# A change to a kernel

A Trainium2 kernel in raw Bass. Each change is traced through the code before it is run; then its result is given, and at the end why.

## The inputs

From the reference program:

~~~python
D_MODEL = 1024
BATCH = 1
SEQ = 256
DEPTH = 1
MIX_WIDTH = D_MODEL
RET_HEADS = 4
RET_DK = MIX_WIDTH // (2 * RET_HEADS)
RET_DV = MIX_WIDTH // (2 * RET_HEADS)
RET_WIDTH = RET_HEADS * RET_DV
RET_CHUNK = 128
DIFF_HEADS = 4
DIFF_DQK = MIX_WIDTH // (4 * DIFF_HEADS)
DIFF_DV = 2 * DIFF_DQK
DIFF_WIDTH = DIFF_HEADS * DIFF_DV
Q_BLOCK = 128
IN_SPLITS = [RET_HEADS * RET_DK, RET_HEADS * RET_DK, RET_WIDTH, RET_WIDTH,
             DIFF_HEADS * 2 * DIFF_DQK, DIFF_HEADS * 2 * DIFF_DQK, DIFF_WIDTH]
IN_COLS = sum(IN_SPLITS)
IN_OFFSETS = [int(o) for o in np.cumsum(IN_SPLITS)[:-1]]
PEER_HEADS = 8
PEER_TOPK = 16
N_KEYS = 128
N_EXPERTS = N_KEYS * N_KEYS
PEER_DQ = 256
PEER_TOKEN_BLOCK = 128
RMS_EPS = 1e-6
NEG_INF = -1e30
CHUNK = 64
EPS = 1e-6
A_HEADS = 8
A_DK = 128
A_DV = 128
A_QK = A_HEADS * A_DK
A_V = A_HEADS * A_DV
CONV_W = 4
CONV_CH = 2 * A_QK + A_V
B_HEADS = 8
B_DK = 128
B_DV = 128
B_K = B_HEADS * B_DK
B_V = B_HEADS * B_DV
P_HEADS = 8
P_DKEY = 256
def setup_inputs(seed=0):
    out = dict(first_inputs(seed))
    for name, value in second_inputs(seed + 1).items():
        if name != "x":
            out[name + "_2"] = value
    return out
def setup_inputs(seed=0):
    import zlib
    import numpy as np
    out = dict(_drawn_inputs(seed))
    spreads = {}
    factors = {'diff_lambda': 3.109,
     'a_onorm_2': 35.802,
     'b_lower_bound_2': 5.116,
     'b_onorm_2': 41.431,
     'final_norm_2': 22.877,
     'norm2_2': 13.837}
    for name, (base, spread) in spreads.items():
        noise = np.random.default_rng([zlib.crc32(name.encode()), seed]).standard_normal(out[name].shape)
        drawn = base * np.exp(spread * noise) if base else spread * noise
        out[name] = jnp.asarray(drawn.astype(out[name].dtype))
    for name, factor in factors.items():
        out[name] = (out[name] * factor).astype(out[name].dtype)
    return out
~~~

## The kernel

This version passes the check below. Parts that the changes do not touch are left out, as marked.

~~~python
import itertools
from contextlib import ExitStack
import numpy as np
import concourse.bass as bass
from concourse import mybir
F32 = mybir.dt.float32
F32R = mybir.dt.float32r
U32 = mybir.dt.uint32
ALU = mybir.AluOpType
ACT = mybir.ActivationFunctionType
AX = mybir.AxisListType.X
P = 128
T = 256
NT = 2
D = 1024
NC = D // P
# ... lines 17 to 27 left out
    def wait_ge(self, sem, value):
        if self.met.get(sem, 0) < value:
            self.met[sem] = value
            if self.eng is not None:
                self.eng.wait_ge(sem, value)
# ... lines 33 to 61 left out
def build(nc, d, out):
    ctx = ExitStack()
    with ctx:
# ... lines 65 to 69 left out
        xA = sb("xA", NT * D)[:, :].rearrange("p (t n) -> p t n", t=NT)
        xh = sb("xh", NC * T, F32R)
        xl = sb("xl", NC * T, F32R)
        xn = [z[:, :].rearrange("p (c t) -> p c t", c=NC) for z in (xh, xl)]
# ... lines 74 to 80 left out
        banks = ctx.enter_context(nc.psum_tensor("pb", [P, 8 * 512], F32))
        pb = [banks[:, b * 512:(b + 1) * 512] for b in range(8)]
        sems, count, at = {}, {}, {}
        def up(name, key=None, by=1):
            if name not in sems:
                sems[name] = ctx.enter_context(nc.semaphore(name))
            count[name] = count.get(name, 0) + by
            if key is not None:
                at[key] = (sems[name], count[name])
            return sems[name], by
        def on(key):
            if not counting:
                return at[key]
            return at.get(key, (None, 0))
# ... lines 95 to 99 left out
        ones = cst[:, 3 * P:4 * P]
        masks = [cst[:, (4 + k) * P:(5 + k) * P] for k in range(NLEV)]
        signs = [cst[:, (4 + NLEV + k) * P:(5 + NLEV + k) * P] for k in range(NLEV)]
        gains = {"mix": cols[:, 0:8], "ffn1": cols[:, 8:16], "n1": cols[:, 16:24], "ffn2": cols[:, 24:32]}
        c_lb = cols[:, 32:48].rearrange("p (r h) -> p r h", r=2)
        c_sub, c_aon, c_bon = (cols[:, 48 + k:49 + k] for k in range(3))
# ... lines 106 to 108 left out
        def bc(ap, n):
            return ap.unsqueeze(len(ap.shape)).to_broadcast([*ap.shape, n])
# ... lines 111 to 125 left out
        junk = region(22528, 2048, t=2)
        part_sums = small[:, 432:440].rearrange("p (t i) -> p t i", t=2)
        scale_of = {"mix": small[:, 440:442], "ffn1": small[:, 442:444], "ffn2": small[:, 442:444]}
        FT = region(0, 4096, c=16)
        TK = region(4096, 3072, t=2)
        RD = region(24576, 1024, h=4)
        BI = region(24576 + 1024, 1536, h=4)
        mix = region(8192, 2048, t=2)
# ... lines 134 to 141 left out
        keys = region(28672, 2048, c=16)
# ... lines 143 to 170 left out
        AG = region(14336, 2048, t=2)
# ... lines 172 to 176 left out
        LT, X, XT, Y = (region(o, 2048, g=4).rearrange("p g (s n) -> p g s n", s=4)
# ... lines 178 to 186 left out
        BV = region(16384, 2048, t=2)
        BG = region(18432, 2048, t=2)
        YA = region(14336, 2048, t=2)
        GA = region(0, 2048, t=2)
        GB = region(12288, 2048, t=2)
# ... lines 192 to 212 left out
        ga, gb = region(0, 2048), region(12288, 2048)
        plan = []
        for name, n, whole in (("w_in", 28, 0), ("w_out", 8, 0), ("wq", 16, 0),
                               ("w_in2", 56, 0), ("wa", 4, 1), ("w_in2", 24, 0), ("wa", 4, 1), ("wb", 8, 0), ("w_out2", 8, 0),
                               ("wq2", 16, 0)):
            base = sum(1 for e in plan if e[0] == name)
# ... lines 219 to 225 stand in the diff
        pieces = [(k, half) for k, e in enumerate(plan) if not e[2] for half in range(2)]
        pieces_of = {k: [] for k in range(len(plan))}
        for p, (k, half) in enumerate(pieces):
# ... lines 229 to 232 left out
        for p, (k, _) in enumerate(pieces):
            first_piece.setdefault(plan[k][0], p)
        def by_pool(p):
            name, i, _ = plan[pieces[p][0]]
# ... lines 237 to 245 left out
        for n in range(SLOTS):
            sems[f"w_slot{n}"] = ctx.enter_context(nc.semaphore(f"w_slot{n}"))
# ... lines 248 to 265 left out
        place = {}
        def tensor_program(pq, pe):
            opened, held, uses, kept = [0], {}, [0] * 8, set()
            taken_pieces, taken_blocks = [0], [0]
            def bank(key, b=None):
                while b is None:
                    if opened[0] % 8 not in kept:
                        b = opened[0] % 8
                    opened[0] += 1
                if b in held:
                    pq.wait_ge(*on(("taken", held[b])))
                held[b] = key
                place[key] = b
                uses[b] += 1
                at[("taken", key)] = (bank_taken[b], uses[b])
                return pb[b]
# ... lines 282 to 285 left out
            def full(key):
                return up(f"pe_full{place[key]}", ("full", key))
            def mm3(o, lh, ll, rh, rl, start, stop):
                pe.matmul(o, lh, rl, start=start, stop=False, skip_group_check=True)
                pe.matmul(o, ll, rh, start=False, stop=False, skip_group_check=True)
                return pe.matmul(o, lh, rh, start=False, stop=stop, skip_group_check=True)
            def piece(name):
                p = taken_pieces[0]
                taken_pieces[0] = p + 1
                assert plan[pieces[p][0]][0] == name
                taken_blocks[0] = pieces[p][0] + 1
                pq.wait_ge(*on(("lo", p)))
                return p, *split(p)
            def used(p, key=None):
                if key is None:
                    return up("pe_used", ("used", p))
                step = full(key)
                at[("used", p)] = at[("full", key)]
                return step
# ... lines 305 to 311 left out
            def by_feature(*a):
                for _ in by_feature_pieces(*a):
                    pass
            def by_feature_pieces(key, name, tag, after=None):
                o = bank(key)
                for q in range(4):
                    if q == 1 and after:
                        after()
                    p, hi, lo = piece(name)
                    hi, lo = (z.rearrange("p (c n) -> p c n", c=2) for z in (hi, lo))
                    pq.wait_ge(*on(("taken", (tag, q))))
                    for cc in range(2):
                        c = 2 * q + cc
                        for n in range(2):
                            s = slice(n * P, (n + 1) * P)
                            ins = mm3(o[:, n * T:(n + 1) * T], hi[:, cc, s], lo[:, cc, s], xn[0][:, c, :], xn[1][:, c, :],
# ... lines 328 to 346 stand in the diff
                    k = taken_blocks[0]
# ... lines 348 to 351 left out
                    for t in range(NT):
                        for c in range(4 * half, 4 * half + 4):
                            pq.wait_ge(*on(("taken", (tag, c // 2))))
                            ins = pe.matmul(o[:, t * T:(t + 1) * T], lhs[:, c, t * P:(t + 1) * P], w[:, c % 4, :],
                                            start=c == 0 and t == 0, stop=c == NC - 1, skip_group_check=True)
                    if half == 0:
                        ins.then_inc(*up("pe_whole", ("whole", k)))
# ... lines 359 to 367 stand in the diff
                        ins = pe.transpose(o[:, cc * T + t * P:cc * T + (t + 1) * P], xA[:, t, c * P:(c + 1) * P], ident)
                ins.then_inc(*full((tag, c2)))
# ... lines 370 to 416 left out
            for k, (name, i) in enumerate(first):
# ... lines 418 to 433 left out
                    retained()
# ... lines 435 to 442 stand in the diff
                for c2 in c2s:
                    o = bank(("w_out", c2))
                    for cc in range(2):
                        for t in range(NT):
                            c = 2 * c2 + cc
                            ins = pe.transpose(o[:, cc * T + t * P:cc * T + (t + 1) * P], mix[:, t, c * P:(c + 1) * P], ident)
                    ins.then_inc(*full(("w_out", c2)))
# ... lines 450 to 485 stand in the diff
                    pq.wait_ge(*on(("taken", (wq, i))))
# ... lines 487 to 709 left out
            for q in range(2):
                o = bank(("A10", q))
                pq.wait_ge(*on("carry"))
                for s in range(4):
                    h = 4 * q + s
                    ex = EX[1].rearrange("p (h t n) -> p h t n", h=8, t=2)
# ... lines 716 to 723 stand in the diff
                    pq.wait_ge(*on(("taken", ("lev", NLEV - 1, q))))
# ... lines 725 to 739 left out
            def summed_features(c2):
                o = bank(("w_out2", c2))
                pq.wait_ge(*on(("summed", c2)))
                for cc in range(2):
                    for t in range(NT):
                        c = 2 * c2 + cc
                        ins = pe.transpose(o[:, cc * T + t * P:cc * T + (t + 1) * P], ga[:, t * D + c * P:t * D + (c + 1) * P],
                                           ident)
# ... lines 748 to 775 stand in the diff
            pos, cut, cap = [0], [0], [mixer2]
            def ahead(n):
                pos[0] += n
                while cut[0] < min(pos[0] + PARTS, cap[0]):
                    p = cut[0]
                    aq.wait_ge(*landed(pieces[p][0]))
                    if p >= PARTS:
                        aq.wait_ge(*on(("used", p - PARTS)))
                    ac.activation(split(p)[0], raw(p), ACT.Copy).then_inc(*up("a_hi", ("hi", p)))
                    cut[0] = p + 1
            def full(key):
                return on(("full", key))
            def taken(key):
                return bank_taken[place[key]], 1
            def copy(dst, src, key):
                aq.wait_ge(*full(key))
                ac.activation(dst, src, ACT.Copy).then_inc(*taken(key))
            def half(key, n=2):
                return pb[place[key]][:, :].rearrange("p (c t) -> p c t", c=n)
            def bank4(key):
                return four(pb[place[key]][:, :])
# ... lines 797 to 806 stand in the diff
                for c2 in c2s:
                    aq.wait_ge(*full((tag, c2)))
                    for cc in range(2):
# ... lines 810 to 827 stand in the diff
                mx, sm = (small[:, 24 + 32 * t + 8 * z:32 + 32 * t + 8 * z] for z in range(2))
# ... lines 829 to 833 left out
            def turned(t):
                n = P * (t + 1)
                for h in (0, 2):
                    copy(region(18432 + (4 * t + h) * T, n), pb[place["aT", t, h]][:, 0:n], ("aT", t, h))
# ... lines 838 to 849 stand in the diff
                for q in range(4):
                    ahead(1)
                    if (k, q) == (2, 3):
                        aq.wait_ge(*on("lam_sums"))
                        ac.activation(small[:, 18:20], small[:, 16:18], ACT.Exp).then_inc(*up("a_lam", "lam_exps"))
# ... lines 855 to 862 left out
                    if (k, q) == (11, 3):
                        for t in range(NT):
# ... lines 865 to 882 stand in the diff
# ... lines 883 to 889 left out
                def keyed(i):
                    aq.wait_ge(*on((tag, "rs")))
                    aq.wait_ge(*full(("S", e, i)))
                    for t in range(NT):
                        ins = ac.activation(S[:, t, 2 * i:2 * i + 2, :], bank4(("S", e, i))[:, 2 * t:2 * t + 2, :], ACT.Copy,
                                            scale=scale_of[tag][:, t:t + 1])
# ... lines 896 to 900 left out
                def weighted(k):
# ... lines 902 to 905 left out
                    ac.activation(weight_of[:, k:k + 1], acted[:, k:k + 1], ACT.Copy,
                                  scale=gate[:, k:k + 1]).then_inc(*up("a_weight", ("weight", e, k)))
                    if k >= 4:
                        aq.wait_ge(*on(("weighed", e, k - 4)))
                    aq.wait_ge(*on(("weight", e, k)))
                    ac.activation(diags[:, k % 4, :], ident, ACT.Copy,
                                  scale=weight_of[:, k:k + 1]).then_inc(*up("a_diag", ("diag", e, k)))
# ... lines 913 to 917 left out
                def row_root(t):
# ... lines 919 to 925 stand in the diff
# ... lines 926 to 958 left out
            def scaled_hi(t, c):
                aq.wait_ge(*on(("full", ("wq", 7))))
                aq.wait_ge(*full(("n1", t, c // 2)))
                ac.activation(xn[0][:, c, t * P:(t + 1) * P], pb[place["n1", t, c // 2]][:, c % 2 * P:(c % 2 + 1) * P], ACT.Copy,
                              scale=gains["n1"][:, c:c + 1]).then_inc(*up("a_xh", ("n1", "xh", t, c)))
# ... lines 964 to 970 left out
# ... lines 971 to 988 stand in the diff
                if key[0] == "ya":
# ... lines 990 to 992 left out
            def delta_gates():
# ... lines 994 to 997 left out
                ac.activation(v2(sv["beta"]), abp[:, :, 0:8], ACT.Tanh, scale=0.5).then_inc(*up("a_delta", "beta_tanh"))
# ... lines 999 to 1021 left out
            def conv_tanh(i):
# ... lines 1023 to 1026 left out
                ac.activation(tm, CT[:, 2 * i:2 * i + 2, :], ACT.Tanh, scale=0.5).then_inc(*up("a_conv", ("conv_tanh", i)))
# ... lines 1028 to 1035 left out
            ac.activation(p2, p2, ACT.Exp).then_inc(*up("a_lb", "lb_exps"))
# ... lines 1037 to 1064 stand in the diff
                copy(X[:, g], bank4(("X", 0, g)), ("X", 0, g))
# ... lines 1066 to 1098 left out
            for lev in range(NLEV):
# ... lines 1100 to 1102 left out
                if lev == 4:
                    aq.wait_ge(*on("ends"))
                    ac.activation(EX[1], EX[1], ACT.Exp).then_inc(*up("a_hgrn", "ends_exp"))
            copy(A10[:, 0:4, :], bank4(("A10", 0)), ("A10", 0))
            item()
            for t in range(NT):
                copy(ob4[:, t, 0:4, :], bank4(("OB", t, 0)), ("OB", t, 0))
            item()
# ... lines 1111 to 1126 stand in the diff
            def ahead(n):
                pos[0] += n
                while cut[0] < min(pos[0] + PARTS, cap[0]):
                    p = cut[0]
                    if not by_pool(p):
                        hi, lo = split(p)
                        vq.wait_ge(*on(("hi", p)))
                        ve.tensor_tensor(lo, raw(p), hi.bitcast(F32), ALU.subtract).then_inc(*up("v_lo", ("lo", p)))
                    cut[0] = p + 1
            def full(key):
                return on(("full", key))
            def taken(key):
                return bank_taken[place[key]], 1
            def copy(dst, src, key):
                vq.wait_ge(*full(key))
                ve.tensor_copy(dst, src).then_inc(*taken(key))
            def half(key, n=2):
                return pb[place[key]][:, :].rearrange("p (c t) -> p c t", c=n)
# ... lines 1145 to 1152 left out
            def features_lo(tag, gain, c2s=range(4)):
                for c2 in c2s:
                    vq.wait_ge(*on((tag, "xh", 2 * c2 + 1)))
                    for cc in range(2):
                        c = 2 * c2 + cc
                        ins = ve.scalar_tensor_tensor(xn[1][:, c, :], pb[place[tag, c2]][:, cc * T:(cc + 1) * T], gain(c),
                                                      xn[0][:, c, :].bitcast(F32), ALU.mult, ALU.subtract)
                    ins.then_inc(*taken((tag, c2)))
# ... lines 1161 to 1163 left out
            def head_squares(tag, o, ss, tmp):
                ve.tensor_tensor(tmp, o, o, ALU.mult).then_inc(*up("v_norm", (tag, "sq")))
                vq.wait_ge(*on((tag, "sq")))
                ve.tensor_reduce(ss, tmp, AX, ALU.add).then_inc(*up("v_norm", (tag, "ss")))
                vq.wait_ge(*on((tag, "ss")))
                mean(tag, ss, 1.0 / P)
            def head_scaled(tag, o, ss):
                inverse_root(tag, ss)
# ... lines 1172 to 1180 stand in the diff
                if tag == "mix":
# ... lines 1182 to 1199 stand in the diff
                if c2 == 0:
# ... lines 1201 to 1250 left out
            def turned(t):
                n = P * (t + 1)
                for h in (1, 3):
                    copy(region(18432 + (4 * t + h) * T, n), pb[place["aT", t, h]][:, 0:n], ("aT", t, h))
# ... lines 1255 to 1262 left out
                ve.tensor_tensor(tmp, o, o, ALU.mult).then_inc(*up("v_norm", (key, "sq")))
                vq.wait_ge(*on((key, "sq")))
                ve.tensor_reduce(ss, tmp, AX, ALU.add).then_inc(*up("v_norm", (key, "ss")))
# ... lines 1266 to 1269 left out
                ve.tensor_tensor(o, o, bc(ss, P), ALU.mult).then_inc(*up("v_norm", (key, "normed")))
# ... lines 1271 to 1284 left out
            def gated(t):
                tmp = region(12288 + t * 512, 512)
                vq.wait_ge(*on(("rg", "tanh", t)))
                ve.tensor_scalar(tmp, tmp, 0.5, 0.5, ALU.mult, ALU.add).then_inc(*up("v_gate", ("rg", "half", t)))
                vq.wait_ge(*on(("rg", "half", t)))
                ve.tensor_tensor(tmp, tmp, TK[:, t, 512:1024], ALU.mult).then_inc(*up("v_gate", ("rg", "silu", t)))
                vq.wait_ge(*on(("rg", "silu", t)))
                ve.tensor_tensor(mix[:, t, 0:512], mix[:, t, 0:512], tmp, ALU.mult).then_inc(*up("v_gate", ("mixed", t)))
            def evacuate(k):
                name, i = first[k]
# ... lines 1295 to 1302 stand in the diff
                                     ALU.mult).then_inc(*taken(key))
# ... lines 1304 to 1348 left out
            for t in range(NT):
                ahead(2)
                scaled_rows(("attn", t), head_view(t, 512), small[:, 88 + 4 * t:92 + 4 * t])
# ... lines 1352 to 1358 stand in the diff
                    t, h = divmod(j, 8)
# ... lines 1360 to 1441 left out
                def added(t):
                    for hf in range(2):
                        vq.wait_ge(*on(("y", e, t) if hf == 0 else ("weighed", e, (t + 1) * 8 * K - 1)))
                        xs = xA[:, t, hf * 512:(hf + 1) * 512]
                        ve.tensor_tensor(xs, pb[place["y", e, t, hf]][:, :], xs, ALU.add).then_inc(*taken(("y", e, t, hf)))
                def final_mean(t):
                    key, r = ("fin", e, t), fin_r[:, t:t + 1]
                    vq.wait_ge(*on(("fin_squares", e, t, 1)))
                    ve.tensor_tensor(r, fin_ss[:, t, 0:1], fin_ss[:, t, 1:2], ALU.add).then_inc(*up("v_norm", (key, "sum")))
                    vq.wait_ge(*on((key, "sum")))
                    mean(key, r, 1.0 / D)
                def final(t):
# ... lines 1454 to 1456 left out
                    for hf in range(2):
# ... lines 1458 to 1464 stand in the diff
                for _ in chosen(0):
                    pass
# ... lines 1467 to 1804 left out
            ve.tensor_tensor(Oflat, Oflat, AGf, ALU.mult).then_inc(*up("v_gate", "delta"))
# ... lines 1806 to 1844 left out
            for t in range(NT):
# ... lines 1846 to 1852 stand in the diff
            ve.tensor_tensor(OB, OB, BGf, ALU.mult).then_inc(*up("v_gate", "hgrn"))
            for _ in range(5):
# ... lines 1855 to 1863 stand in the diff
                item()
            for i in range(4):
                vq.wait_ge(*on(("taken", ("ya", i))))
            vq.wait_ge(*on("ga_half"))
# ... lines 1868 to 1887 stand in the diff
            def ahead(n):
                pos[0] += n
                while cut[0] < min(pos[0] + PARTS, cap[0]):
                    p = cut[0]
                    if by_pool(p):
                        hi, lo = split(p)
                        gq.wait_ge(*on(("hi", p)))
                        gp.tensor_tensor(lo, raw(p), hi.bitcast(F32), ALU.subtract).then_inc(*up("g_lo", ("lo", p)))
                    cut[0] = p + 1
            gq.wait_ge(*on(("ld_x", 3)))
# ... lines 1898 to 1965 left out
        for _ in range(2):
# ... lines 1967 to 1976 left out
        def _(eng):
            tensor_program(Lane(eng), nc.tensor)
        @block.scalar
        def _(eng):
            scalar_program(Lane(eng), nc.scalar)
        @block.vector
        def _(eng):
            vector_program(Lane(eng), nc.vector)
        @block.gpsimd
        def _(eng):
            gpsimd_program(Lane(eng), nc.gpsimd)
        @block.sync
        def _(eng):
            sync_program(Lane(eng), nc.sync)
def kernel(**inputs):
# ... lines 1992 to 2001 stand in the diff
        return np.ascontiguousarray(s.reshape(2, 8, P, P).transpose(0, 3, 1, 2)).reshape(2, P, 1024)
# ... lines 2003 to 2008 left out
    main2 = np.concatenate([part[n] for n in ("aq", "ak", "av", "ag", "bf", "bq", "bi", "bg", "ga", "gb")], axis=1)
# ... lines 2010 to 2017 left out
    sk2 = a["sub_keys_2"][0].transpose(1, 0, 2, 3).reshape(16, P, P)
    data = {
# ... lines 2020 to 2030 stand in the diff
# ... lines 2031 to 2040 left out
~~~

## The check

Each version is built for the chip and then run in the instruction-level simulator with its race detector on. The run must end, and the outputs must be finite and agree with the reference within bounds. A version can fail by a data race, a semaphore race, a deadlock, NaN or inf, wrong values, a read of memory that it has not written, or a refusal by the build. The simulator fills memory that was never written with NaN and refuses most reads of bytes that still belong to an earlier tile.

## Change 1, to the kernel above

~~~diff
--- before.py
+++ after.py
@@ -219,7 +219,7 @@
             if name == "w_in":
                 blocks = [*range(16, 24), *range(16), *range(24, 28)]
             elif name in ("w_out", "w_out2"):
-                blocks = [*range(0, 8, 2), *range(1, 8, 2)]
+                blocks = [0, 1, 4, 5, 2, 3, 6, 7]
             else:
                 blocks = [base + i for i in range(n)]
             plan += [(name, b, bool(whole)) for b in blocks]
@@ -328,19 +328,30 @@
                                       c == 0 and n == 0, c == NC - 1)
                     ins.then_inc(*used(p, key if q == 3 else None))
                     yield
+            def pair_pieces(os, key, name, tag, phase):
+                for c in range(4 * phase, 4 * phase + 4):
+                    p, hi, lo = piece(name)
+                    pq.wait_ge(*on(("taken", (tag, c // 2))))
+                    for t in range(NT):
+                        s = slice(t * P, (t + 1) * P)
+                        ins = mm3(os[t], xn[0][:, c, s], xn[1][:, c, s], hi, lo, c == 0, c == NC - 1)
+                        if c == NC - 1 and t == 0:
+                            ins.then_inc(*full((*key, 0)))
+                    ins.then_inc(*used(p, (*key, 1) if c == NC - 1 else None))
+                    if c == 3:
+                        at[("front", key)] = on(("used", p))
+                    yield
+            pairs = {}
             def by_token(key, name, tag):
-                o = bank(key)
-                for q in range(4):
-                    p, hi, lo = piece(name)
-                    hi, lo = (z.rearrange("p (c n) -> p c n", c=2) for z in (hi, lo))
-                    pq.wait_ge(*on(("taken", (tag, q))))
-                    for cc in range(2):
-                        c = 2 * q + cc
-                        for t in range(NT):
-                            s = slice(t * P, (t + 1) * P)
-                            ins = mm3(o[:, t * T:(t + 1) * T], xn[0][:, c, s], xn[1][:, c, s], hi[:, cc, :], lo[:, cc, :],
-                                      c == 0 and t == 0, c == NC - 1)
-                    ins.then_inc(*used(p, key if q == 3 else None))
+                what, i = key
+                key = what, i // 2
+                if i % 2 == 0:
+                    pairs[key] = [bank((*key, t)) for t in range(NT)]
+                    kept.update(place[(*key, t)] for t in range(NT))
+                for _ in pair_pieces(pairs[key], key, name, tag, i % 2):
+                    pass
+                if i % 2:
+                    kept.difference_update(place[(*key, t)] for t in range(NT))
             def by_token_whole(key, name, tag, lhs):
                 o = bank(key)
                 for half in range(2):
@@ -359,9 +370,10 @@
                     else:
                         ins.then_inc(*full(key))
                         at[("whole", k)] = at[("full", key)]
-            def turned(tag, c2, ready):
+            def turned(tag, c2, *ready):
                 o = bank((tag, c2))
-                pq.wait_ge(*on(ready))
+                for key in ready:
+                    pq.wait_ge(*on(key))
                 for cc in range(2):
                     for t in range(NT):
                         c = 2 * c2 + cc
@@ -435,8 +447,8 @@
                 if k in (9, 10):
                     turn_probs(k - 9)
                 if k == 10:
-                    for i in range(2):
-                        pq.wait_ge(*on(("taken", ("rv", i))))
+                    for t in range(NT):
+                        pq.wait_ge(*on(("taken", ("rv", 0, t))))
                     for t in range(NT):
                         retention(t)
             def mixed_features(c2s):
@@ -450,36 +462,31 @@
             pq.wait_ge(*on(("mixed", 0)))
             pq.wait_ge(*on(("mixed", 1)))
             mixed_features((0, 1))
-            for i in range(2):
-                pq.wait_ge(*on(("taken", ("dv", i))))
+            for t in range(NT):
+                pq.wait_ge(*on(("taken", ("dv", 0, t))))
             for t in range(NT):
                 values(t)
-            x1 = []
+            x1 = {}
             for half in range(2):
                 if half:
                     pq.wait_ge(*on(("attended", 0)))
                     pq.wait_ge(*on(("attended", 1)))
                     mixed_features((2, 3))
-                for i in range(4):
+                for i in range(2):
                     if not half:
-                        x1.append(bank(("x1", i)))
-                    for q in range(2 * half, 2 * half + 2):
-                        p, hi, lo = piece("w_out")
-                        hi, lo = (z.rearrange("p (c n) -> p c n", c=2) for z in (hi, lo))
-                        pq.wait_ge(*on(("taken", ("w_out", q))))
-                        for cc in range(2):
-                            c = 2 * q + cc
-                            for t in range(NT):
-                                s = slice(t * P, (t + 1) * P)
-                                ins = mm3(x1[i][:, t * T:(t + 1) * T], xn[0][:, c, s], xn[1][:, c, s], hi[:, cc, :], lo[:, cc, :],
-                                          c == 0 and t == 0, c == NC - 1)
-                        ins.then_inc(*used(p, ("x1", i) if q == 3 else None))
-                    if half and i:
-                        turned(("raw", 1), i - 1, ("taken", ("x1", i - 1)))
+                        x1[i] = [bank(("x1", i, t)) for t in range(NT)]
+                    for n, _ in enumerate(pair_pieces(x1[i], ("x1", i), "w_out", "w_out", half)):
+                        if (half, i, n) == (1, 1, 1):
+                            for c2 in range(2):
+                                turned(("raw", 1), c2, ("taken", ("x1", 0, 0)), ("taken", ("x1", 0, 1)))
             def experts(e, wq):
                 raw = ("raw", e)
+                def turned_last():
+                    x = "x1" if e == 1 else "x3"
+                    for c2 in range(2, 4):
+                        turned(raw, c2, ("taken", (x, 1, 0)), ("taken", (x, 1, 1)))
                 def item(i):
-                    by_feature((wq, i), wq, raw, None if i else lambda: turned(raw, 3, ("taken", ("x1" if e == 1 else "x3", 3))))
+                    by_feature((wq, i), wq, raw, None if i else turned_last)
                 def keyed(i):
                     o = bank(("S", e, i))
                     pq.wait_ge(*on(("keys", e)))
@@ -716,8 +723,9 @@
                     ins = pe.matmul(o[:, s * P:(s + 1) * P], ex[:, h, 0, :], ex[:, h, 1, :], start=True, stop=True)
                 ins.then_inc(*full(("A10", q)))
             item()
-            for i in range(4):
-                pq.wait_ge(*on(("taken", ("bi", i))))
+            for i in range(2):
+                for t in range(NT):
+                    pq.wait_ge(*on(("taken", ("bi", i, t))))
             for t in range(NT):
                 for q in range(2):
                     o = bank(("OB", t, q))
@@ -748,28 +756,21 @@
                 ins.then_inc(*full(("w_out2", c2)))
             for i in range(4):
                 by_token(("yb", i), "wb", "wb")
-                if i >= 2:
-                    summed_features(i - 2)
-            x3 = []
+                if i == 2:
+                    summed_features(0)
+                    summed_features(1)
+            x3 = {}
             for half in range(2):
-                for i in range(4):
+                for i in range(2):
                     if not half:
-                        x3.append(bank(("x3", i)))
-                    for q in range(2 * half, 2 * half + 2):
-                        p, hi, lo = piece("w_out2")
-                        hi, lo = (z.rearrange("p (c n) -> p c n", c=2) for z in (hi, lo))
-                        pq.wait_ge(*on(("taken", ("w_out2", q))))
-                        for cc in range(2):
-                            c = 2 * q + cc
-                            for t in range(NT):
-                                s = slice(t * P, (t + 1) * P)
-                                ins = mm3(x3[i][:, t * T:(t + 1) * T], xn[0][:, c, s], xn[1][:, c, s], hi[:, cc, :], lo[:, cc, :],
-                                          c == 0 and t == 0, c == NC - 1)
-                        ins.then_inc(*used(p, ("x3", i) if q == 3 else None))
-                    if not half and i in (1, 2):
-                        summed_features(i + 1)
-                    if half and i:
-                        turned(("raw", 2), i - 1, ("taken", ("x3", i - 1)))
+                        x3[i] = [bank(("x3", i, t)) for t in range(NT)]
+                    for n, _ in enumerate(pair_pieces(x3[i], ("x3", i), "w_out2", "w_out2", half)):
+                        if (half, i, n) == (0, 1, 0):
+                            summed_features(2)
+                            summed_features(3)
+                        if (half, i, n) == (1, 1, 1):
+                            for c2 in range(2):
+                                turned(("raw", 2), c2, ("taken", ("x3", 0, 0)), ("taken", ("x3", 0, 1)))
             experts(2, "wq2")
             assert taken_pieces[0] == len(pieces)
         def scalar_program(aq, ac):
@@ -797,10 +798,10 @@
             def root(dst, tag):
                 aq.wait_ge(*on((tag, "mean")))
                 ac.activation(dst, dst, ACT.Sqrt).then_inc(*up("a_root", (tag, "root")))
-            def squares(tag, i, ready):
-                aq.wait_ge(*on(ready))
+            def squares(tag, i, ready, n=T):
                 for t in range(NT):
-                    ac.activation(junk[:, t, i * T:(i + 1) * T], xA[:, t, i * T:(i + 1) * T], ACT.Square,
+                    aq.wait_ge(*on(ready[t]))
+                    ac.activation(junk[:, t, i * n:(i + 1) * n], xA[:, t, i * n:(i + 1) * n], ACT.Square,
                                   accum_out=part_sums[:, t, i:i + 1]).then_inc(*up("a_squares", (tag, "squares", i, t)))
             def features_hi(tag, gain, free, c2s=range(4)):
                 aq.wait_ge(*on(free))
@@ -810,18 +811,17 @@
                         c = 2 * c2 + cc
                         ac.activation(xn[0][:, c, :], pb[place[tag, c2]][:, cc * T:(cc + 1) * T], ACT.Copy,
                                       scale=gain(c)).then_inc(*up("a_xh", (tag, "xh", c)))
-            def residual(x, e, n):
-                for i in range(4):
-                    ahead(n)
-                    squares(f"ffn{e}", i, ("taken", (x, i)))
-                    if i:
-                        features_hi(("raw", e), lambda c: gains[f"ffn{e}"][:, c:c + 1], ("taken", (x, i)), (i - 1,))
+            def residual(x, e):
+                ahead(4)
+                squares(f"ffn{e}", 0, [("taken", (x, 0, t)) for t in range(NT)], 512)
+                features_hi(("raw", e), lambda c: gains[f"ffn{e}"][:, c:c + 1], ("taken", (x, 0, 1)), (0, 1))
+                ahead(4)
             for c2 in range(4):
                 features_hi("mix", lambda c: gains["mix"][:, c:c + 1], "ld_cols", (c2,))
                 if c2 == 0:
                     ahead(0)
             for i in range(4):
-                squares("mix", i, ("ld_x", i))
+                squares("mix", i, [("ld_x", i)] * 2)
             root(scale_of["mix"], "mix")
             def exps(t, js):
                 n = P * (t + 1)
@@ -838,12 +838,11 @@
             def evacuate(k):
                 name, i = first[k]
                 dst = first_dst[name]
-                if i == 0 and name in ("rv", "rg", "dv"):
-                    aq.wait_ge(*full((name, i)))
-                    for t in range(NT):
-                        ins = ac.activation(TK[:, t, dst:dst + T], half((name, i))[:, t, :], ACT.Copy,
-                                            scale=scale_of["mix"][:, t:t + 1])
-                    ins.then_inc(*taken((name, i)))
+                if i == 1 and name in ("rv", "rg", "dv"):
+                    key = (name, 0, 0)
+                    aq.wait_ge(*full(key))
+                    ac.activation(TK[:, 0, dst:dst + 512], pb[place[key]][:, :], ACT.Copy,
+                                  scale=scale_of["mix"][:, 0:1]).then_inc(*taken(key))
             for k in range(14):
                 if k:
                     evacuate(k - 1)
@@ -865,18 +864,19 @@
                             root(small[:, 8 + 4 * t:12 + 4 * t], ("ry", t))
                     if (k, q) == (12, 1):
                         for t in range(NT):
-                            aq.wait_ge(*on(("taken", ("rg", 1))))
+                            aq.wait_ge(*on(("taken", ("rg", 0, t))))
                             aq.wait_ge(*on(("ry", t, "normed")))
                             ac.activation(region(12288 + t * 512, 512), TK[:, t, 512:1024], ACT.Tanh,
                                           scale=0.5).then_inc(*up("a_tanh", ("rg", "tanh", t)))
-            features_hi("w_out", lambda c: ones[:, 0:1], ("full", ("dv", 1)), (0, 1))
+            evacuate(13)
+            features_hi("w_out", lambda c: ones[:, 0:1], ("full", ("dv", 0, 1)), (0, 1))
             for t in range(NT):
                 ahead(1)
                 root(small[:, 88 + 4 * t:92 + 4 * t], ("attn", t))
             ahead(6)
             aq.wait_ge(*on("sub_gain"))
-            features_hi("w_out", lambda c: c_sub, ("full", ("dv", 1)), (2, 3))
-            residual("x1", 1, 2)
+            features_hi("w_out", lambda c: c_sub, ("full", ("dv", 0, 1)), (2, 3))
+            residual("x1", 1)
             def experts(e, wq):
                 tag, x = f"ffn{e}", "x1" if e == 1 else "x3"
                 def queried(i):
@@ -919,7 +919,8 @@
                     aq.wait_ge(*on(("row_mean", t)))
                     ac.activation(row_r[:, t, :], row_r[:, t, :], ACT.Sqrt, scale=1.0 / D).then_inc(
                         *up("a_root", ("row_root", t)))
-                features_hi(("raw", e), lambda c: gains[tag][:, c:c + 1], ("taken", (x, 3)), (3,))
+                features_hi(("raw", e), lambda c: gains[tag][:, c:c + 1], ("taken", (x, 1, 1)), (2, 3))
+                squares(tag, 1, [("taken", (x, 1, t)) for t in range(NT)], 512)
                 root(scale_of[tag], tag)
                 item(0)
                 keyed(0)
@@ -971,18 +972,23 @@
             ahead(PARTS - 4)
             def evacuate(key):
                 name, i = key
-                aq.wait_ge(*full(key))
+                if name in ("bf", "bq", "ya"):
+                    aq.wait_ge(*full(key))
                 if name == "bf":
                     ac.activation(BF[:, 2 * i:2 * i + 2, :], half(key), ACT.Tanh, scale=0.5).then_inc(*taken(key))
                 if name == "bq":
                     ac.activation(BQ[:, 2 * i:2 * i + 2, :], half(key), ACT.Tanh, scale=0.5).then_inc(
                         *up("a_bq", ("bq_tanh", i)))
-                if name in ("bi", "ya"):
-                    dst = BV if name == "bi" else YA
-                    ac.activation(dst[:, :, i * T:(i + 1) * T], half(key), ACT.Copy).then_inc(*taken(key))
-                if name in ("bg", "ga", "gb"):
-                    dst = {"bg": BG, "ga": GA, "gb": GB}[name]
-                    ac.activation(dst[:, :, i * T:(i + 1) * T], half(key), ACT.Tanh, scale=0.5).then_inc(*taken(key))
+                if name == "ya":
+                    ac.activation(YA[:, :, i * T:(i + 1) * T], half(key), ACT.Copy).then_inc(*taken(key))
+                for t in range(NT) if i % 2 else ():
+                    key, s = (name, i // 2, t), slice(i // 2 * 512, i // 2 * 512 + 512)
+                    if name == "bi":
+                        copy(BV[:, t, s], pb[place[key]][:, :], key)
+                    if name in ("bg", "ga", "gb"):
+                        dst = {"bg": BG, "ga": GA, "gb": GB}[name]
+                        aq.wait_ge(*full(key))
+                        ac.activation(dst[:, t, s], pb[place[key]][:, :], ACT.Tanh, scale=0.5).then_inc(*taken(key))
             left = iter(fillers)
             def item():
                 key = next(left)
@@ -1037,28 +1043,30 @@
             for _ in gate_steps:
                 pass
             ahead(4)
-            copy(AG[:, :, 0:T], half(("ag", 0)), ("ag", 0))
+            def gate_rows(i):
+                for t in range(NT):
+                    copy(AG[:, t, i * 512:(i + 1) * 512], pb[place["ag", i, t]][:, :], ("ag", i, t))
             for n, (g, t) in enumerate((g, t) for g in range(6) for t in range(NT)):
                 if n % 2 == 0:
                     copy(QK[:, t, 4 * g:4 * g + 4, :], bank4(("qk", g, t)), ("qk", g, t))
             ahead(4)
-            copy(AG[:, :, T:2 * T], half(("ag", 1)), ("ag", 1))
+            gate_rows(0)
             decay_gaps((0, 1))
             ahead(4)
             decay_gaps((2, 3))
-            copy(AG[:, :, 2 * T:3 * T], half(("ag", 2)), ("ag", 2))
             root(nrm, "unit")
             for q in range(4):
                 aq.wait_ge(*on(("taken", ("D", q))))
             ac.activation(DT, DT, ACT.Exp, scale=-1.0).then_inc(*up("a_delta", "D_exp"))
             ahead(4)
-            copy(AG[:, :, 3 * T:4 * T], half(("ag", 3)), ("ag", 3))
+            gate_rows(1)
             for _ in range(EARLY):
                 item()
             for c2 in range(0, 12, 2):
                 copy(CT[:, 2 * c2:2 * c2 + 2, :], half(("back", c2)), ("back", c2))
-            for i in range(4):
-                aq.wait_ge(*on(("taken", ("ag", i))))
+            for i in range(2):
+                for t in range(NT):
+                    aq.wait_ge(*on(("taken", ("ag", i, t))))
             ac.activation(gate_a, AGf, ACT.Tanh, scale=0.5).then_inc(*up("a_tanh", "ag_tanh"))
             item()
             for g in range(4):
@@ -1111,16 +1119,17 @@
             root(small[:, 408:424], "hgrn")
             for _ in range(5):
                 item()
-            features_hi("wb", lambda c: c_bon, ("full", ("gb", 3)))
+            features_hi("wb", lambda c: c_bon, ("full", ("gb", 1, 1)))
             for _ in range(2):
                 item()
-            for i in range(4):
+            for i in range(3):
                 ahead(4)
-            features_hi("w_out2", lambda c: ones[:, 0:1], ("full", ("yb", 3)), (0, 1))
+            features_hi("w_out2", lambda c: ones[:, 0:1], ("front", ("yb", 1)), (0, 1))
             ahead(4)
-            features_hi("w_out2", lambda c: ones[:, 0:1], ("full", ("yb", 3)), (2, 3))
             ahead(4)
-            residual("x3", 2, 2)
+            features_hi("w_out2", lambda c: ones[:, 0:1], ("full", ("yb", 1, 1)), (2, 3))
+            ahead(4)
+            residual("x3", 2)
             experts(2, "wq2")
         def vector_program(vq, ve):
             pos, cut, cap = [0], [0], [mixer2]
@@ -1172,9 +1181,10 @@
                 ve.tensor_tensor(o, o, bc(ss, P), ALU.mult).then_inc(*up("v_norm", (tag, "normed")))
             def row_scale(tag):
                 r = scale_of[tag]
-                for i in range(4):
+                n = 4 if tag == "mix" else 2
+                for i in range(n):
                     vq.wait_ge(*on((tag, "squares", i, 1)))
-                ve.tensor_reduce(r, part_sums, AX, ALU.add).then_inc(*up("v_norm", (tag, "sum")))
+                ve.tensor_reduce(r, part_sums[:, :, 0:n], AX, ALU.add).then_inc(*up("v_norm", (tag, "sum")))
                 vq.wait_ge(*on((tag, "sum")))
                 mean(tag, r, 1.0 / D)
                 inverse_root(tag, r)
@@ -1182,18 +1192,19 @@
                     for t in range(NT):
                         ins = ve.tensor_scalar(diag[:, t, :], ident, r[:, t:t + 1], None, ALU.mult)
                     ins.then_inc(*up("v_scaled", (tag, "diag")))
-            def residual(x, e, n):
+            def residual(x, e):
                 if e == 2:
                     for t in range(NT):
                         vq.wait_ge(*on(("final", 1, t)))
-                for i in range(4):
-                    ahead(n)
-                    xs = xA[:, :, i * T:(i + 1) * T]
-                    vq.wait_ge(*full((x, i)))
-                    ve.tensor_tensor(xs, half((x, i)), xs, ALU.add).then_inc(*taken((x, i)))
-                    if i:
-                        features_lo(("raw", e), lambda c: gains[f"ffn{e}"][:, c:c + 1], (i - 1,))
-                at[(f"ffn{e}", "x", 1)] = on(("taken", (x, 3)))
+                for i in range(2):
+                    ahead(4)
+                    for t in range(NT):
+                        xs = xA[:, t, i * 512:(i + 1) * 512]
+                        vq.wait_ge(*full((x, i, t)))
+                        ve.tensor_tensor(xs, pb[place[x, i, t]][:, :], xs, ALU.add).then_inc(*taken((x, i, t)))
+                    if i == 0:
+                        features_lo(("raw", e), lambda c: gains[f"ffn{e}"][:, c:c + 1], (0, 1))
+                at[(f"ffn{e}", "x", 1)] = on(("taken", (x, 1, 1)))
             vq.wait_ge(*on("ld_cols"))
             for c2 in range(4):
                 features_lo("mix", lambda c: gains["mix"][:, c:c + 1], (c2,))
@@ -1295,8 +1306,10 @@
                 dst = first_dst[name]
                 key = (name, i)
                 if i == 1 and name in ("rv", "rg", "dv"):
+                    key = (name, 0, 1)
                     vq.wait_ge(*full(key))
-                    ve.tensor_tensor(TK[:, :, dst + T:dst + 2 * T], half(key), bc(scale_of["mix"], T), ALU.mult).then_inc(*taken(key))
+                    ve.tensor_scalar(TK[:, 1, dst:dst + 512], pb[place[key]][:, :], scale_of["mix"][:, 1:2], None,
+                                     ALU.mult).then_inc(*taken(key))
                 if name in ("dq", "dk", "rq", "rk"):
                     vq.wait_ge(*full(key))
                     ve.tensor_tensor(FT[:, dst + 2 * i:dst + 2 * i + 2, :], half(key), bm(rows_of, 2),
@@ -1352,7 +1365,7 @@
                 at[("attended", t)] = on((("attn", t), "normed"))
             ahead(4)
             features_lo("w_out", lambda c: c_sub, (2, 3))
-            residual("x1", 1, 2)
+            residual("x1", 1)
             def experts(e, wq):
                 tag = f"ffn{e}"
                 def chosen(j):
@@ -1458,7 +1471,7 @@
                         s = slice(hf * 512, (hf + 1) * 512)
                         ve.scalar_tensor_tensor(xA[:, t, s], xA[:, t, s], r, final_by[:, s], ALU.mult,
                                                 ALU.mult).then_inc(*up("v_final", ("final", e, t, hf)))
-                features_lo(("raw", e), lambda c: gains[tag][:, c:c + 1], (3,))
+                features_lo(("raw", e), lambda c: gains[tag][:, c:c + 1], (2, 3))
                 row_scale(tag)
                 vq.wait_ge(*on((tag, "rs")))
                 ahead(12 - PARTS)
@@ -1846,7 +1859,9 @@
                 for q in range(2):
                     vq.wait_ge(*on(("taken", ("OB", t, q))))
             head_norm("hgrn", OBs, small[:, 408:424], scr.rearrange("p (s n) -> p s n", s=16))
-            vq.wait_ge(*on(("taken", ("bg", 3))))
+            for i in range(2):
+                for t in range(NT):
+                    vq.wait_ge(*on(("taken", ("bg", i, t))))
             ve.tensor_scalar(BGf, BGf, 0.5, 0.5, ALU.mult, ALU.add).then_inc(*up("v_gate", "bg_half"))
             vq.wait_ge(*on("bg_half"))
             vq.wait_ge(*on(("hgrn", "normed")))
@@ -1855,9 +1870,10 @@
                 item()
             flush()
             features_lo("wb", lambda c: c_bon)
-            for i in range(4):
-                vq.wait_ge(*on(("taken", ("gb", i))))
-                vq.wait_ge(*on(("taken", ("ga", i))))
+            for i in range(2):
+                for t in range(NT):
+                    vq.wait_ge(*on(("taken", ("gb", i, t))))
+                    vq.wait_ge(*on(("taken", ("ga", i, t))))
             ve.tensor_scalar(gb, gb, 0.5, 0.5, ALU.mult, ALU.add).then_inc(*up("v_gate", "gb_half"))
             ve.tensor_scalar(ga, ga, 0.5, 0.5, ALU.mult, ALU.add).then_inc(*up("v_gate", "ga_half"))
             for _ in range(2):
@@ -1868,20 +1884,26 @@
             ve.tensor_tensor(ga, ga, region(14336, 2048), ALU.mult).then_inc(*up("v_gate", "ga_ya"))
             vq.wait_ge(*on("gb_half"))
             vq.wait_ge(*on("ga_ya"))
-            for i in range(4):
-                ahead(4)
-                key = ("yb", i)
-                z, z2 = GB[:, :, i * T:(i + 1) * T], GA[:, :, i * T:(i + 1) * T]
-                vq.wait_ge(*full(key))
-                if i == 3:
-                    features_lo("w_out2", lambda c: ones[:, 0:1], (0, 1))
-                ve.tensor_tensor(z, half(key), z, ALU.mult).then_inc(*taken(key))
-                vq.wait_ge(*on(("taken", key)))
-                ve.tensor_tensor(z2, z2, z, ALU.add).then_inc(*up("v_gate", ("summed", i)))
+            def summed(i):
+                for t in range(NT):
+                    key, cs = ("yb", i, t), slice(i * 512, (i + 1) * 512)
+                    z, z2 = GB[:, t, cs], GA[:, t, cs]
+                    vq.wait_ge(*full(key))
+                    ve.tensor_tensor(z, pb[place[key]][:, :], z, ALU.mult).then_inc(*taken(key))
+                    vq.wait_ge(*on(("taken", key)))
+                    ve.tensor_tensor(z2, z2, z, ALU.add).then_inc(*up("v_gate", ("summed", 2 * i + 1)))
+                at[("summed", 2 * i)] = on(("summed", 2 * i + 1))
+            ahead(4)
+            ahead(4)
+            summed(0)
+            ahead(4)
+            features_lo("w_out2", lambda c: ones[:, 0:1], (0, 1))
+            ahead(4)
+            summed(1)
             ahead(4)
             features_lo("w_out2", lambda c: ones[:, 0:1], (2, 3))
             ahead(4)
-            residual("x3", 2, 2)
+            residual("x3", 2)
             experts(2, "wq2")
         def gpsimd_program(gq, gp):
             pos, cut, cap = [0], [0], [mixer2]
@@ -1992,10 +2014,16 @@
     import concourse.bacc as bacc
     from concourse.bass_utils import run_bass_kernel_spmd
     a = {n: np.asarray(v) for n, v in inputs.items()}
-    def weight(w, n):
-        w = w.reshape(NC, P, -1)[:, :, :n * 256].reshape(NC, P, n, 256)
-        w = w.reshape(2, 4, P, n, 256)
-        return np.ascontiguousarray(w.transpose(3, 0, 2, 1, 4)).reshape(2 * n, P, 1024)
+    def weight(w, n, pairs=()):
+        w = w.reshape(NC, P, -1)[:, :, :n * 256]
+        blocks = []
+        for g in range(n // 2):
+            z = w[:, :, g * 512:(g + 1) * 512]
+            if g in pairs:
+                blocks.append(z.reshape(4, 2, P, 512).transpose(0, 2, 1, 3).reshape(4, P, 1024))
+            else:
+                blocks.append(z.reshape(2, 4, P, 2, 256).transpose(3, 0, 2, 1, 4).reshape(4, P, 1024))
+        return np.concatenate(blocks)
     def side_by_side(u, v):
         return np.concatenate([u.reshape(P * P, D), v.reshape(P * P, D)], axis=1)
     def keys(s):
@@ -2020,11 +2048,11 @@
         "x": a["x"].reshape(NT, P, D).transpose(1, 0, 2), "cst": head, "tail": tail, "cols": cols,
         "rows": np.broadcast_to(rows, (P, 272)), "wab": wab,
         "fin1": np.broadcast_to(a["final_norm_g"], (P, D)), "fin2": np.broadcast_to(a["final_norm_2"], (P, D)),
-        "w_in": weight(a["w_in"][0], 14), "w_out": weight(a["w_out"][0], 4), "wq": weight(a["peer_wq"][0], 8),
+        "w_in": weight(a["w_in"][0], 14, (2, 3, 6)), "w_out": weight(a["w_out"][0], 4, (0, 1)), "wq": weight(a["peer_wq"][0], 8),
         "sk": keys(a["peer_subkeys"][0].reshape(16, P, P)), "uv": side_by_side(a["peer_u"][0], a["peer_v"][0]),
         "ffn1": np.broadcast_to(a["norm_ffn_g"], (P, D)), "ffn2": np.broadcast_to(a["norm2_2"], (P, D)),
-        "w_in2": weight(main2, 40), "wa": weight(a["w_branch_a_2"][0], 4), "wb": weight(a["w_branch_b_2"][0], 4),
-        "w_out2": weight(a["w_out_2"][0], 4), "wq2": weight(a["w_pq_2"][0], 8), "sk2": keys(sk2),
+        "w_in2": weight(main2, 40, (6, 7, *range(12, 20))), "wa": weight(a["w_branch_a_2"][0], 4), "wb": weight(a["w_branch_b_2"][0], 4, (0, 1)),
+        "w_out2": weight(a["w_out_2"][0], 4, (0, 1)), "wq2": weight(a["w_pq_2"][0], 8), "sk2": keys(sk2),
         "uv2": side_by_side(a["expert_u_2"][0], a["expert_v_2"][0]),
     }
     nc = bacc.Bacc("TRN2", target_bir_lowering=False, num_devices=1, dynamic_dma_scratch_size=8192)
~~~

### Trace

1. Inventory, in diff order.
- Plan order for `w_out`/`w_out2`.
- `pair_pieces`, `pairs` and `by_token`: two full banks per 512 columns, one per token tile, listed in `kept`.
- `turned(*ready)`; `rv`/`dv` waits; `x1` as 2x2 banks; `turned_last`; `bi` waits; `yb` and `x3` loops with `summed_features` moved.
- Scalar: `squares`, `residual`, `evacuate` (twice), `gate_rows`, tail `ahead` calls and a `front` key.
- Vector: `row_scale`, `residual`, `evacuate`, `bg`/`gb`/`ga` waits, `summed`.
- Host: `weight(..., pairs)`.

2. Does the host layout match the pieces? For a paired group, `z.reshape(4, 2, P, 512).transpose(0, 2, 1, 3)` makes block 4g+b hold chunks 2b and 2b+1, 512 columns each. A piece is half a block, so consecutive pieces are chunks 0, 1, 2, ... For `w_out`, phase 0 needs blocks 0,1 (i=0) and 4,5 (i=1); phase 1 needs 2,3 and 6,7. The list `[0, 1, 4, 5, 2, 3, 6, 7]` is exactly that. The unpaired branch gives (n, half, P, 4, 256), the old bytes.

3. Are the paired groups the right ones? `w_in` has seven 512-column groups: rq, rk, rv, rg, dq, dk, dv; paired are 2, 3, 6 = rv, rg, dv. `main2` has ten 1024-column parts: ag is 6,7; bi, bg, ga, gb are 12 to 19. `wa` stays unpaired and uses `by_token_whole`. Agreement.

4. Matmul legality. `os[t]` is [P, 512] fp32, one bank; the moving operand is 512 wide. `start` is true only at c=0 on the first of three matmuls, and each tile has its own bank. The Trainium skill's PSUM page says first_mm clears the whole bank in written quadrants; no other group shares the bank. Between x1 phases the bits persist.

5. Increments. At c=7, t=0 raises `full((*key, 0))`; `used(p, (*key, 1))` raises the other. Both names have a `place`, since `bank((*key, t))` was called. Each opened bank needs one taken: `evacuate` gives (name,0,0) on scalar and (name,0,1) on vector; `copy` gives ag and bi; Tanh gives bg, ga, gb; `residual` and `summed` give one each. Counts match `uses[b]`.

6. `dv` on scalar: evacuation moved from i=0 to i=1, that is k=13, while the loop reaches only `evacuate(12)`. Is dv tile 0 lost? The added `evacuate(13)` supplies it, before `features_hi("w_out"...)`. The vector already handled i=1. `TK[:, 0, 512:1024]` is read by Tanh after `("taken", ("rg", 0, t))`, and vector's `gated` follows the tanh.

7. xn overwriting. `front` for ("yb",1) is the used count of chunk 3 in the second pair. `features_hi("w_out2", (0, 1))` writes chunks 0..3 while yb phase 1 reads 4..7 only. Chunks 4..7 wait for `full(("yb", 1, 1))`. Under residual, chunks 0..3 are rewritten after `("taken", (x, 0, 1))`; that follows phase 1 of i=0, which follows phase 0 of i=1 in tensor order, matmuls completing in program order. Chunks 4..7 wait for (x,1,1). No live read is hit.

8. Piece pacing at the end of mixer 2, numbering yb's first piece 0, assuming scalar's position there is 0. Old scalar: 16+4+4+8 = 32. New: 12+4+4+4+8 = 32. Vector: 4+4+4+4+4+4+8 = 32. Yb uses 0..15, x3 16..31.

9. Hang there? Scalar at 12 waits for used 11 (yb item 2). Tensor then does `summed_features(0)`, `(1)`, needing `summed(0)`; vector reaches it at position 8, needing hi that scalar made at 8. Scalar's features_hi and vector's features_lo follow. Scalar at 16 and 20 needs yb3 and x3 phase 0 i=0, neither needing `summed(1)`. Vector at 16 runs `summed(1)`. Tensor passes piece 20, then `summed_features(2)`, `(3)`. Scalar at 20 has hi 20 and GpSimd makes lo 20. No cycle.

10. Banks there, relative: yb 0,1,2,3; w_out2 4,5; x3[0] 6,7; x3[1] 0,1 (freed by `summed(0)`); w_out2 2,3 on 2,3 (freed by `summed(1)`); raw 0,1 on 4,5; wq item on 6; raw 2,3 on 7,0. The last waits for x3 (1,0), which `turned_last` needs anyway. Closed.

11. Residual hang? Tensor stops after chunk 5 of x(1) phase 1 for taken (x,0,*). Vector's first `ahead(4)` needs only hi up to 24+4+PARTS-1, which scalar makes after used 27, so the adds run. Scalar's square and raw features follow, then its second ahead waits for 28..31, which tensor issues after `turned`. `turned_last` runs at q=1 of item 0, with raw 0 already taken for q=0.

12. Summed naming: key `2*i+1` is raised twice and `at` keeps the second count; columns i*512.. cover c2 = 2i and 2i+1. Tensor waits for both tiles.

13. Squares: two 512-column parts; `row_scale` reduces `part_sums[:, :, 0:n]` with n=2, so stale columns 2 and 3 are excluded; mix keeps 4. Squares 1 moves after features_hi (2,3) but before `root`, and vector waits for it. Who next writes the `junk` bytes is left out.

14. AG: `gate_rows(0)` sits where ag 1 was copied, `gate_rows(1)` where ag 3 was, so no write is earlier. BV, BG, GA, GB also write at the odd item. Readers wait for all four keys.

15. Kept pairs leave six rotating banks during fillers. Whether an explicit `bank(key, b)` or a group of more than six unevacuated banks meets an open pair stands in left-out lines. The visible rotation skips `kept` and waits for taken after release. For rv, scalar's `evacuate(9)` comes at k=10 before that k's pacing, so the retention wait is met.

16. Weighing: layout, counts, xn reuse and pacing all close. The riskiest new access is `features_hi("w_out2", ...)` on chunks 0..3 during yb phase 1, closed by `at[("front", key)] = on(("used", p))` and the 4..7 chunk range. The residual risk is bank pressure in unseen filler regions. The forecast is a pass.

Verdict before the run: it passes the check (chance of passing: 80 in 100).

### Result

The version passed the check. It also gave the right result on a Trainium2 chip.

## Why change 1 passed

A near version deadlocked:

~~~text
DeadlockException: Deadlock detected!
simulate(): machine quiescent with 27 timeline(s) still parked — deadlock:
  core 0 I-11578: parked on SemWait { wait: SyncWait { sync_type: semaphore, id: 115, ant_name: Some("pe_full3"), wait_mode: sem_ge_imm, wait_value: Some(6), wait_reg: None }, receive_overhead_ns: 7 }
  core 0 I-15266: parked on SemWait { wait: SyncWait { sync_type: semaphore, id: 125, ant_name: Some("a_hi"), wait_mode: sem_ge_imm, wait_value: Some(64), wait_reg: None }, receive_overhead_ns: 35 }
[cut]
~~~

From that version to this one:

~~~diff
--- before.py
+++ after.py
@@ -869,4 +869,5 @@
                             ac.activation(region(12288 + t * 512, 512), TK[:, t, 512:1024], ACT.Tanh,
                                           scale=0.5).then_inc(*up("a_tanh", ("rg", "tanh", t)))
+            evacuate(13)
             features_hi("w_out", lambda c: ones[:, 0:1], ("full", ("dv", 0, 1)), (0, 1))
             for t in range(NT):
~~~

The easiest place to break is the release of the first `dv` bank. `evacuate` on the scalar queue now acts at `i == 1` instead of `i == 0`. In the plan, blocks 16 to 23 come first, then 0 to 15, then 24 to 27, so item `("dv", 1)` is k=13. The loop `for k in range(14)` calls only `evacuate(k - 1)`, ending at 12. The added `evacuate(13)` after the loop is therefore the only scalar release of `("dv", 0, 0)`. The tensor queue waits on `("taken", ("dv", 0, t))` before `values(t)`. The rule, from the code, is that each awaited bank release needs an issued increment.

The near version differs by that one line. Without it the tensor queue stops before `values(t)`, and the later fills and piece casts never come. The message shows waits on `pe_full3` >= 6 and `a_hi` >= 64. These are likely downstream: w_in has 56 pieces, and the 64th cast lies in w_out, behind the attention work. The message gives each wait an instruction number but neither its queue nor its line of code, and the rest of it is cut.

The old kernel evacuated scalar's `dv` item at k=12, which the loop reaches.

The trace in hindsight. Step 6 decided it: "the loop reaches only `evacuate(12)`", closed by `evacuate(13)`. The recount of pieces (32 on scalar and on vector from the start of `wb`), paired groups and release counts holds. One detail of step 11 is false: it says that tensor issues pieces 28..31 after `turned`, but the condition `(half, i, n) == (1, 1, 1)` runs `turned` after chunks 4 and 5, so pieces 28 and 29 come before it and only 30 and 31 after. The step's conclusion does not change. The vector's own call of `evacuate` for k=13, the junk reuse in step 13 and the filler bank pressure in step 15 rest on left-out lines; the pass settles them for the simulator, and the chip run gave the right result. The step traced the missing release but did not follow it to the tensor wait before `values(t)`.

To carry over. When a software-pipelined loop evacuates item k-1 and a change moves an engine's release from an earlier item to the last one, check that the final item is evacuated after the loop and before the wait that needs its bank.
